# A change to a kernel

A Trainium2 kernel in Tile. Each change is traced through the code before it is run; then its result is given, and at the end why.

## The inputs

From the reference program:

~~~python
D_MODEL = 1024
BATCH = 1
SEQ = 2048
DEPTH = 1
DEC_BATCH = 1
DEC_SEQ = 2048
PAST_LEN = 128
N_MEM = 256
HEAD_DIM = 64
D_HYENA = 512
D_CONF = 256
D_XATTN = 256
N_XHEADS = D_XATTN // HEAD_DIM
D_MIX = D_HYENA + D_CONF + D_XATTN
SHORT_K = 3
CONF_K = 31
FILT_BANDS = 16
FILT_EMB = 1 + 2 * FILT_BANDS
FILT_HIDDEN = 64
DECAY_TARGET = 1e-2
FAST_DECAY_PCT = 0.3
SLOW_DECAY_PCT = 1.5
EPS = 1e-6
P_HY_U = 3 * D_HYENA
P_HY_G = D_HYENA
P_CF_GLU = 2 * D_CONF
P_CF_G = D_CONF
P_XA_Q = D_XATTN
P_XA_G = D_XATTN
D_IN = P_HY_U + P_HY_G + P_CF_GLU + P_CF_G + P_XA_Q + P_XA_G
SPLITS = (P_HY_U,
          P_HY_U + P_HY_G,
          P_HY_U + P_HY_G + P_CF_GLU,
          P_HY_U + P_HY_G + P_CF_GLU + P_CF_G,
          P_HY_U + P_HY_G + P_CF_GLU + P_CF_G + P_XA_Q)
kernel_name = "hybrid_hyena_conformer_memattn_encoder"
_drawn_inputs = setup_inputs
def setup_inputs(seed: int = 0) -> dict:
    key = jax.random.key(seed)
    ks = iter(jax.random.split(key, 40))
    def nrm(shape, scale):
        return jax.random.normal(next(ks), shape, jnp.float32) * scale
    def gain(shape):
        return 1.0 + nrm(shape, 0.02)
    return {
        "x_prompt": nrm((BATCH, SEQ, D_MODEL), 1.0),
        "x_sample": nrm((DEC_BATCH, DEC_SEQ, D_MODEL), 1.0),
        "mem_prompt": nrm((BATCH, N_MEM, D_MODEL), 1.0),
        "mem_sample": nrm((DEC_BATCH, N_MEM, D_MODEL), 1.0),
        "norm_g": gain((DEPTH, D_MODEL)),
        "mem_norm_g": gain((DEPTH, D_MODEL)),
        "w_in": nrm((DEPTH, D_MODEL, D_IN), D_MODEL ** -0.5),
        "hy_short_w": nrm((DEPTH, SHORT_K, P_HY_U), SHORT_K ** -0.5),
        "hy_short_b": nrm((DEPTH, P_HY_U), 0.01),
        "hy_f_w1": nrm((DEPTH, FILT_EMB, FILT_HIDDEN), FILT_EMB ** -0.5),
        "hy_f_b1": nrm((DEPTH, FILT_HIDDEN), 0.1),
        "hy_f_fr1": 1.0 + nrm((DEPTH, FILT_HIDDEN), 0.05),
        "hy_f_w2": nrm((DEPTH, FILT_HIDDEN, FILT_HIDDEN), FILT_HIDDEN ** -0.5),
        "hy_f_b2": nrm((DEPTH, FILT_HIDDEN), 0.1),
        "hy_f_fr2": 1.0 + nrm((DEPTH, FILT_HIDDEN), 0.05),
        "hy_f_w3": nrm((DEPTH, FILT_HIDDEN, FILT_HIDDEN), FILT_HIDDEN ** -0.5),
        "hy_f_b3": nrm((DEPTH, FILT_HIDDEN), 0.1),
        "hy_f_fr3": 1.0 + nrm((DEPTH, FILT_HIDDEN), 0.05),
        "hy_f_w4": nrm((DEPTH, FILT_HIDDEN, 2 * D_HYENA), 0.03 * FILT_HIDDEN ** -0.5),
        "hy_skip": nrm((DEPTH, D_HYENA), 0.1),
        "cf_dw_w": nrm((DEPTH, CONF_K, D_CONF), CONF_K ** -0.5),
        "cf_dw_b": nrm((DEPTH, D_CONF), 0.01),
        "cf_ln_g": gain((DEPTH, D_CONF)),
        "cf_ln_b": nrm((DEPTH, D_CONF), 0.01),
        "xa_w_kv": nrm((DEPTH, D_MODEL, 2 * D_XATTN), D_MODEL ** -0.5),
        "w_out": nrm((DEPTH, D_MIX, D_MODEL), D_MIX ** -0.5),
        "final_g": gain((D_MODEL,)),
    }
def setup_inputs(seed=0):
    import zlib
    import numpy as np
    out = dict(_drawn_inputs(seed))
    spreads = {}
    factors = {'norm_g': 8.0,
     'mem_norm_g': 64.0,
     'hy_short_b': 25.333,
     'hy_f_b1': 3.551,
     'hy_f_fr1': 8.0,
     'hy_f_fr2': 8.0,
     'hy_f_fr3': 8.0,
     'cf_dw_b': 64.0,
     'cf_ln_g': 64.0,
     'cf_ln_b': 64.0,
     'final_g': 7.837}
    for name, (base, spread) in spreads.items():
        noise = np.random.default_rng([zlib.crc32(name.encode()), seed]).standard_normal(out[name].shape)
        drawn = base * np.exp(spread * noise) if base else spread * noise
        out[name] = __import__('jax').numpy.asarray(drawn.astype(out[name].dtype))
    for name, factor in factors.items():
        out[name] = (out[name] * factor).astype(out[name].dtype)
    return out
~~~

## The kernel

This version passes the check below. Parts that the changes do not touch are left out, as marked.

~~~python
import math
from collections import deque
from contextlib import ExitStack
import numpy as np
import concourse.bass as bass
import concourse.tile as tile
from concourse import mybir
from concourse._compat import with_exitstack
F32 = mybir.dt.float32
F32R = mybir.dt.float32r
BF16 = mybir.dt.bfloat16
AF = mybir.ActivationFunctionType
ALU = mybir.AluOpType
AX = mybir.AxisListType
P = 128
L = 2048
D = 1024
KC = D // P
NB = 4
TB = 512
EPS = 1e-6
CK = 31
CH = CK // 2
MAGIC = 12582912.0
C1, C2, C3 = 6.28125, 0.0019350051879882812, 3.0199159819e-07
PI_SAFE = 3.1415925
COL_X0, COL_X1, COL_V, COL_ZH = 0, 512, 1024, 1536
COL_CV, COL_CG, COL_ZC, COL_Q, COL_ZX = 2048, 2304, 2560, 2816, 3072
def _tables():
# ... lines 30 to 47 left out
    k1 = np.arange(64)
    phi = 2 * np.pi * ((m[:32, :, None] * k1[None, None, :]) % 4096) / 4096
    c, sn = np.cos(phi), np.sin(phi)
    t1 = np.zeros((2, 2, 32, 32, 2, 2, 64))
# ... lines 52 to 56 left out
    ct, st = c.transpose(2, 1, 0) / 4096, sn.transpose(2, 1, 0) / 4096
    t4[0, :, :, 0], t4[1, :, :, 0] = ct, -st
    t4[0, :, :, 1], t4[1, :, :, 1] = st, ct
    kk = np.arange(32)
    ph = 2 * np.pi * ((m[:, :, None] * kk[None, None, :]) % 4096) / 4096
    tf = np.zeros((2, 64, 32, 2, 2, 32))
    for q in range(2):
        tf[q, :, :, q, 0], tf[q, :, :, q, 1] = np.cos(ph)[:, q::2], -np.sin(ph)[:, q::2]
        tf[q, :, :, q, 1, 0] = ((-1.0) ** n1)[:, None]
    psi = 2 * np.pi * ((n2[:, None] * n2[None, :]) % 64) / 64
    cp, sp = np.cos(psi), np.sin(psi)
    def s2(cc, ss):
        return np.block([[cc, -ss], [ss, cc]])
    def s3(cc, ss):
        return np.block([[cc, ss], [-ss, cc]])
    cpr, spr = cp[:, ::-1], sp[:, ::-1]
    kz = s2(cp, sp)
    kz[64:] = 0
    th = 2 * np.pi * n2[:, None] / 128
    kh = np.zeros((128, 128))
    kh[64:, :64] = np.cos(th) * cp - np.sin(th) * sp
    kh[64:, 64:] = -np.cos(th) * sp - np.sin(th) * cp
    stab = np.stack([s2(cp, sp), s2(cpr, spr), s3(cp.T, sp.T), s3(cpr.T, spr.T), kz, kh], axis=1)
    out = {
        "zt": zt.reshape(66, L), "negt": negt, "delta": np.tile(deltas[None], (128, 1)),
        "t1": t1.reshape(128, 32, 256), "t4": t4.reshape(128, 64, 64), "tf": tf.reshape(128, 32, 128),
        "stab": stab, "ident": np.eye(128),
    }
    return {k: np.ascontiguousarray(v, dtype=f32) for k, v in out.items()}
@with_exitstack
def kernel_body(ctx: ExitStack, tc: tile.TileContext, a: dict):
    nc = tc.nc
    LEAD, BR, FR, PF = 8, 7, 1.0, 0
    AQ = 22
    NBT, F5, F2, ML, LP, HB = 6, 2, 3, 0, 1, 4
    PS = bass.MemoryType.PSUM
    xs = (a["x_prompt"], a["x_sample"])
    mems = (a["mem_prompt"], a["mem_sample"])
    outs = (a["y0"], a["y1"])
    dram = ctx.enter_context(tc.tile_pool(name="dram", bufs=1, space=bass.MemoryType.DRAM))
    HD = [[dram.tile([P, L + 2 * CH], F32, name=f"hd{g}{c}") for c in range(2)] for g in range(2)]
    SZ = [[dram.tile([P, L], F32, name=f"sz{g}{c}") for c in range(2)] for g in range(2)]
    QS = [[dram.tile([2, 64, 2, L], F32R, name=f"qs{g}{c}") for c in range(2)] for g in range(2)]
    ZX = [[dram.tile([P, L], F32, name=f"zx{g}{c}") for c in range(2)] for g in range(2)]
    KB = [dram.tile([P, 2048], F32R, name=f"kb{g}") for g in range(2)]
    VT = [dram.tile([P, 1536], F32R, name=f"vt{g}") for g in range(2)]
    YN = [[dram.tile([P, L], F32, name=f"yn{g}{c}") for c in range(2)] for g in range(2)]
    UU = dram.tile([32, 4, P, 2, 2, 32], F32, name="uu")
    GG = dram.tile([32, 4, P, 2, 64], F32, name="gg")
    XF = dram.tile([64, 2, 33, 512], F32, name="xf")
    X1 = dram.tile([64, 2, 65, 512], F32, name="x1d")
    AA = dram.tile([64, 2, 65, 512], F32, name="aa")
    const = ctx.enter_context(tc.tile_pool(name="const", bufs=1))
    tiny = ctx.enter_context(tc.tile_pool(reuse_waits="tile", name="tiny", bufs=4))
    ident = const.tile([P, P], F32, name="ident")
    va = const.tile([P, 70], F32, name="va")
    vb = const.tile([P, 68], F32, name="vb")
    nc.gpsimd.dma_start(ident, a["ident"])
    nc.gpsimd.dma_start(va, a["va"])
    ones = const.tile([P, P], F32R, name="ones")
    one = const.tile([P, 1], F32, name="one")
    nc.gpsimd.memset(one, 1.0 / 256)
    nc.scalar.copy(ones, one.broadcast_to([P, P]))
    wf = const.tile([P, 384], F32, name="wf")
    dk = const.tile([P, TB + 32], F32, name="dk")
    eps = const.tile([P, 1], F32, name="eps")
    nc.gpsimd.memset(eps, EPS)
    mhalf = const.tile([P, 1], F32, name="mhalf")
    nc.gpsimd.memset(mhalf, -0.5)
    cnt = [0]
    def nm(s):
        cnt[0] += 1
        return f"{s}_{cnt[0]}"
    def psum(c, **tags):
        pools = {t: c.enter_context(tc.tile_pool(reuse_waits="tile", name=nm("ps" + t), bufs=b, space=PS)) for t, b in tags.items()}
        def mk(t):
            return lambda: pools[t].tile([P, TB], F32, tag=t, name=nm(t))
        return [mk(t) for t in tags]
    bgq, fq = deque(), deque()
    def bg(n, q=bgq):
        for _ in range(min(n, len(q))):
            q.popleft()()
    def split(hi, lo, src, sub_eng=None):
        nc.scalar.copy(hi, src)
        (sub_eng or nc.gpsimd).tensor_tensor(lo, src, hi.bitcast(F32), op=ALU.subtract)
    def rstd_of(src, junk):
        ss = tiny.tile([P, 1], F32, tag="ss", name=nm("ss"))
        nc.scalar.activation(junk, src, AF.Square, accum_out=ss)
        nc.vector.tensor_scalar(ss, ss, 1.0 / D, EPS, op0=ALU.mult, op1=ALU.add)
        nc.gpsimd.tensor_tensor(ss, ss, mhalf, op=ALU.pow)
        return ss
    def parts(tp, u):
        for s in range(2):
            r, ro = slice(64 * s, 64 * s + 64), slice(64 - 64 * s, 128 - 64 * s)
            nc.scalar.copy(u[s][r, :], tp[r, :])
            nc.vector.tensor_tensor(u[s][ro, :], tp[r, :], u[s][r, :].bitcast(F32), op=ALU.subtract)
    with ExitStack() as c1:
        pj, tr, ms = psum(c1, pj=2, tr=2, ms=4)
        xtp = c1.enter_context(tc.tile_pool(reuse_waits="tile", name="xtp", bufs=4))
        bigp = c1.enter_context(tc.tile_pool(reuse_waits="tile", name="bigp", bufs=3))
        wp = c1.enter_context(tc.tile_pool(reuse_waits="tile", name="wp", bufs=8))
        smp = c1.enter_context(tc.tile_pool(reuse_waits="tile", name="smp", bufs=6))
        bgp = c1.enter_context(tc.tile_pool(reuse_waits="tile", name="bgp", bufs=2))
        def big(n=2048, dt=F32):
            return bigp.tile([P, n], dt, tag="big", name=nm("big"))
        def sm(n=TB, dt=F32):
            return smp.tile([P, n], dt, tag="sm", name=nm("sm"))
        def bt(n=TB, dt=F32):
            return bgp.tile([P, n], dt, tag="bg", name=nm("bg"), bufs=NBT)
        def ft(n=TB):
            return bgp.tile([P, n], F32, tag=f"f{n}", name=nm("f"), bufs=F5 if n == TB else F2)
        def cf_background(g):
            def start(st, b, c):
                hb = bt(TB + 2 * CH)
                nc.sync.dma_start(hb, HD[g][c][:, b * TB:b * TB + TB + 2 * CH])
                acc = bt()
                nc.gpsimd.tensor_scalar(acc, hb[:, 0:TB], vb[:, c:c + 1], vb[:, 62 + c:63 + c],
                                        op0=ALU.mult, op1=ALU.add)
                st["h", c], st["a", c] = hb, acc
            def tap(st, c, k):
                nc.vector.scalar_tensor_tensor(
                    st["a", c], st["h", c][:, k:k + TB], vb[:, 2 * k + c:2 * k + c + 1], st["a", c],
                    op0=ALU.mult, op1=ALU.add)
            def mean(src, tmp):
                mp, hi, lo = ms(), bt(TB, F32R), bt(TB, F32R)
                nc.gpsimd.tensor_tensor(tmp, src[0], src[1], op=ALU.add)
                split(hi, lo, tmp)
                nc.tensor.matmul(mp, ones, hi, start=True, stop=False)
                nc.tensor.matmul(mp, ones, lo, start=False, stop=True)
                return mp
            def center(st):
                mp = mean([st["a", c] for c in range(2)], st["h", 0][:, 0:TB])
                for c in range(2):
                    nc.vector.tensor_tensor(st["a", c], st["a", c], mp, op=ALU.subtract)
            def var(st):
                for c in range(2):
                    st["q", c] = st["h", c][:, 0:TB]
                    nc.scalar.activation(st["q", c], st["a", c], AF.Square)
                vp = mean([st["q", c] for c in range(2)], st["q", 1])
                nc.scalar.activation(st["q", 0], vp, AF.Sqrt, bias=eps)
            def norm(st):
                nc.vector.reciprocal(st["q", 0], st["q", 0])
            def fin(st, c):
                acc = st["a", c]
                nc.gpsimd.tensor_tensor(acc, acc, st["q", 0], op=ALU.mult)
                nc.scalar.activation(acc, acc, AF.Silu, bias=vb[:, 66 + c:67 + c], scale=vb[:, 64 + c:65 + c])
            def outp(st, b, c):
                z = st["q", 1 - c]
                nc.sync.dma_start(z, SZ[g][c][:, b * TB:(b + 1) * TB])
                acc = st["a", c]
                nc.gpsimd.tensor_tensor(acc, acc, z, op=ALU.mult)
                nc.sync.dma_start(YN[g][c][:, b * TB:(b + 1) * TB], acc)
            for b in range(NB):
                st = {}
                for c in range(2):
                    bgq.append(lambda st=st, b=b, c=c: start(st, b, c))
                for k in range(1, CK):
                    for c in range(2):
                        bgq.append(lambda st=st, c=c, k=k: tap(st, c, k))
                for f in (center, var, norm):
                    bgq.append(lambda st=st, f=f: f(st))
                bgq.append(lambda st=st, b=b: (fin(st, 0), fin(st, 1)))
                bgq.append(lambda st=st, b=b: (outp(st, b, 0), outp(st, b, 1)))
        def filter_background():
            fb = big(2048, F32R)
            w4h, w4l, h2h, h2l = (fb[:, i * TB:(i + 1) * TB] for i in range(4))
            def start():
                raw = ft()
                nc.sync.dma_start(raw, a["wf"][:, 384:896])
                split(w4h, w4l, raw)
                nc.sync.dma_start(wf, a["wf"][:, 0:384])
                nc.sync.dma_start(dk[:, 0:TB], a["delta"])
                nc.sync.dma_start(dk[:, TB:TB + 32], a["negt"])
                for t in (h2h, h2l):
                    nc.scalar.activation(t, dk[:, 0:TB], AF.Copy, scale=0.0)
            fw = (wf[0:66, 0:128], wf[:, 128:256], wf[:, 256:384])
            W = 256
            def mlp(st, b, ly):
                if ly == 0:
                    st["h"] = ft(W)
                    nc.sync.dma_start(st["h"][0:66, :], a["zt"][:, b * W:(b + 1) * W])
                h, rows = st["h"], 66 if ly == 0 else P
                ps = ms()
                nc.tensor.matmul(ps[:, 0:W], fw[ly], h[0:rows, :], start=True, stop=True)
                y = ft(W)
                nc.vector.tensor_scalar(y, ps[:, 0:W], va[:, 64 + 2 * ly:65 + 2 * ly], va[:, 65 + 2 * ly:66 + 2 * ly],
                                        op0=ALU.add, op1=ALU.mult)
                k = h
                nc.gpsimd.tensor_scalar(k, y, 1.0 / (2 * math.pi), MAGIC, op0=ALU.mult, op1=ALU.add)
                nc.gpsimd.tensor_scalar(k, k, -MAGIC, 1.0, op0=ALU.add, op1=ALU.mult)
                for cst in (C1, C2, C3):
                    nc.vector.scalar_tensor_tensor(y, k, -cst, y, op0=ALU.mult, op1=ALU.add)
                nc.gpsimd.tensor_scalar(y, y, PI_SAFE, -PI_SAFE, op0=ALU.min, op1=ALU.max)
                if ly < 2:
                    nc.scalar.activation(y, y, AF.Sin)
                    st["h"] = y
                else:
                    nc.scalar.activation(y, y, AF.Sin)
                    for q in range(2):
                        r = slice(q * 64, (q + 1) * 64)
                        hv = [t.rearrange("p (n j) -> p n j", j=64)[r, :, q * 32:(q + 1) * 32] for t in (h2h, h2l)]
                        split(hv[0], hv[1], y[r, :].rearrange("p (n j) -> p n j", n=8))
            def taps(st, b, n):
                n2p = b * 4 + n
                if n % 2 == 0:
                    st["tf"] = ft(W)
                    nc.sync.dma_start(st["tf"], a["tf"][:, n2p:n2p + 2, :].rearrange("p n k -> p (n k)"))
                pw, hs = ms(), slice(n * P, (n + 1) * P)
                nc.tensor.matmul(pw, h2h[:, hs], w4h, start=True, stop=False)
                nc.tensor.matmul(pw, h2h[:, hs], w4l, start=False, stop=False)
                nc.tensor.matmul(pw, h2l[:, hs], w4h, start=False, stop=True)
                fl = ft()
                nc.scalar.activation(fl, dk[:, 0:TB], AF.Exp, scale=dk[:, TB + n2p:TB + n2p + 1])
                nc.vector.tensor_tensor(fl, pw, fl, op=ALU.mult)
                if n2p == 0:
                    sk = ft()
                    nc.sync.dma_start(sk[0:1, 0:TB], a["hy_skip"])
                    nc.gpsimd.memset(fl[32:33, :], 0.0)
                    nc.vector.tensor_tensor(fl[0:1, :], fl[0:1, :], sk[0:1, 0:TB], op=ALU.add)
                px = ms()
                nc.tensor.matmul(px, st["tf"][:, (n % 2) * P:(n % 2 + 1) * P], fl, start=True, stop=True)
                nc.scalar.copy(fl, px)
                nc.sync.dma_start(XF[2 * n2p:2 * n2p + 2, :, 0:32, :].rearrange("n r k c -> (n r) k c"), fl)
            fq.append(start)
            for b in range(8):
                st = {}
                for ly in range(3):
                    fq.append(lambda st=st, b=b, ly=ly: mlp(st, b, ly))
                for n in range(4):
                    fq.append(lambda st=st, b=b, n=n: taps(st, b, n))
        xt = {}
        def normed(xb, src, rows_, g0):
            sq, ss = [], tiny.tile([P, 2], F32, tag="ss2", name=nm("ss"))
            acc = tiny.tile([P, 4], F32, tag="ss4", name=nm("acc"))
            for j in range(4):
                sq.append(bt())
                nc.sync.dma_start(sq[j], rows_[j // 2 * P:(j // 2 + 1) * P, j % 2 * TB:(j % 2 + 1) * TB])
                nc.scalar.activation(sq[j], sq[j], AF.Square, accum_out=acc[:, j:j + 1])
            for k in range(0, KC, 4):
                nc.sync.dma_start(xb[:, k:k + 4, :], src[:, k:k + 4, :])
            nc.vector.tensor_tensor(ss, acc[:, 0:4:2], acc[:, 1:4:2], op=ALU.add)
            nc.vector.tensor_scalar(ss, ss, 1.0 / D / 65536, EPS / 65536, op0=ALU.mult, op1=ALU.add)
            nc.gpsimd.tensor_tensor(ss, ss, mhalf.broadcast_to([P, 2]), op=ALU.pow)
            r = ms()[:, 0:256]
            for t in range(2):
                dg = sq[0][:, t * P:(t + 1) * P]
                nc.vector.tensor_scalar(dg, ident, ss[:, t:t + 1], None, op0=ALU.mult)
                nc.tensor.matmul(r[:, t * P:(t + 1) * P], ones.bitcast(F32), dg, start=True, stop=True)
            for k in range(KC):
                nc.vector.scalar_tensor_tensor(xb[:, k, :], xb[:, k, :], va[:, g0 + k:g0 + k + 1], r,
                                               op0=ALU.mult, op1=ALU.mult)
        def load_x(g, tb, mid=None):
            xn = []
            for h in range(2):
                if h and mid:
                    mid()
                xn.append(big().rearrange("p (k t) -> p k t", k=KC))
                normed(xn[h], a["xt"][g, tb, h], xs[g][0, tb * TB + h * 256:tb * TB + (h + 1) * 256, :], 0)
            return xn
        def build_xt(tb, xn):
            xh = xtp.tile([P, KC, TB], F32R, tag="xh", name=nm("xh"))
            xl = xtp.tile([P, KC, TB], F32R, tag="xl", name=nm("xl"))
            for h in range(2):
                hs = slice(h * 256, (h + 1) * 256)
                for k in range(0, KC, 4):
                    ks = slice(k, k + 4)
                    nc.scalar.copy(xh[:, ks, hs], xn[h][:, ks, :])
                    (nc.gpsimd if k < LP else nc.vector).tensor_tensor(
                        xl[:, ks, hs], xn[h][:, ks, :], xh[:, ks, hs].bitcast(F32), op=ALU.subtract)
            xt[tb] = (xh, xl)
        def load_w(col, first=False):
            r = []
            for h in range(2):
                raw = sm()
                nc.sync.dma_start(raw, a["win"][col // P, :, h * 512:(h + 1) * 512])
                for q in range(2):
                    hi = wp.tile([P, 256], F32R, tag="whi", name=nm("whi"))
                    lo = wp.tile([P, 256], F32R, tag="wlo", name=nm("wlo"))
                    split(hi, lo, raw[:, q * 256:(q + 1) * 256], sub_eng=nc.vector if first and q else None)
                    r.append((hi, lo))
            return r
        def proj(w, tb, n=TB):
            ps = pj()
            xh, xl = xt[tb]
            for t0 in range(0, TB, n):
                ts_ = slice(t0, t0 + n)
                for k in range(KC):
                    hi, lo = (t[:, (k % 2) * P:(k % 2 + 1) * P] for t in w[k // 2])
                    nc.tensor.matmul(ps[:, ts_], hi, xh[:, k, ts_], start=k == 0, stop=False)
                    nc.tensor.matmul(ps[:, ts_], hi, xl[:, k, ts_], start=False, stop=False)
                    nc.tensor.matmul(ps[:, ts_], lo, xh[:, k, ts_], start=False, stop=k == KC - 1)
            return ps
        LAG = 64
        def hy_conv(st, ps, ch, tb, dst=None):
            pt = sm(578)
            if tb == 0:
# ... lines 353 to 369 left out
        def scatter(pm, tok, n):
            return pm.rearrange("p (b a) -> p a b", a=32)[:, tok // 64:(tok + n) // 64, :]
        def rows(ap):
            return ap.rearrange("p (a b) -> p a b", b=64)
        def perm_out(pm, dst, ch, g):
            nc.sync.dma_start(dst[:, ch, :, g, :].rearrange("n c t -> c n t"), pm.rearrange("p (n t) -> p n t", t=64))
        def gate(u, tb, cv):
            out, o, e = cv
            v = scatter(u, tb * TB - LAG + o, e - o)
            nc.gpsimd.tensor_tensor(v, v, out, op=ALU.mult)
        def hy_u(g, i):
            st = {}
            def x1(tb, ps):
                if tb == 0:
                    st["u"] = big()
                hy_conv(st, ps, 4 + i, tb, st["u"])
            def v(tb, ps):
                gate(st["u"], tb, hy_conv(st, ps, 8 + i, tb))
                if tb == NB - 1:
                    for s in range(2):
                        nc.sync.dma_start(UU[:, i, :, s, g, :].rearrange("n c t -> c n t"),
                                          st["u"].rearrange("p (n s t) -> p n s t", s=2, t=32)[:, :, s, :])
            return [(COL_X1 + i * P, x1), (COL_V + i * P, v)]
        def hy_g(g, i):
            st = {}
            def z(tb, ps):
                if tb == 0:
                    st["u"] = big()
                nc.scalar.activation(scatter(st["u"], tb * TB, TB), rows(ps), AF.Silu)
            def x0(tb, ps):
                gate(st["u"], tb, hy_conv(st, ps, i, tb))
                if tb == NB - 1:
                    perm_out(st["u"], GG, i, g)
            return [(COL_ZH + i * P, z), (COL_X0 + i * P, x0)]
        def cf(g, i, small):
            st = {}
            def gt(tb, ps):
                if tb == 0:
                    zt = sm(CH)
                    nc.gpsimd.memset(zt, 0.0)
                    nc.sync.dma_start(HD[g][i][:, 0:CH], zt)
                    nc.sync.dma_start(HD[g][i][:, L + CH:L + 2 * CH], zt)
                    if not small:
                        st["s"] = big()
                st[tb] = sm() if small else st["s"][:, tb * TB:(tb + 1) * TB]
                nc.scalar.activation(st[tb], ps, AF.Sigmoid)
            def cv(tb, ps):
                nc.vector.tensor_tensor(st[tb], ps, st[tb], op=ALU.mult)
                if small:
                    nc.sync.dma_start(HD[g][i][:, CH + tb * TB:CH + (tb + 1) * TB], st[tb])
                elif tb % 2:
                    ds_ = slice((tb - 1) * TB, (tb + 1) * TB)
                    nc.sync.dma_start(HD[g][i][:, CH + (tb - 1) * TB:CH + (tb + 1) * TB], st["s"][:, ds_])
            return [(COL_CG + i * P, gt), (COL_CV + i * P, cv)]
        def silu_out(dst, col):
            def f(tb, ps):
                z = sm()
                nc.scalar.activation(z, ps, AF.Silu)
                nc.sync.dma_start(dst[:, tb * TB:(tb + 1) * TB], z)
            return (col, f)
        def xa_q(g, i):
            def f(tb, ps):
                qh, ql = sm(TB, F32R), sm(TB, F32R)
                nc.scalar.activation(qh, ps, AF.Copy, scale=0.125)
                nc.vector.scalar_tensor_tensor(ql, ps, 0.125, qh.bitcast(F32), op0=ALU.mult, op1=ALU.subtract)
                for j, q in enumerate((qh, ql)):
                    nc.sync.dma_start(QS[g][i][j, :, :, tb * TB:(tb + 1) * TB].rearrange("r h t -> h r t").bitcast(F32),
                                      q.bitcast(F32))
            return (COL_Q + i * P, f)
        def kv_background():
            st = {}
            def norm(g):
                st["m", g] = big().rearrange("p (k t) -> p k t", k=KC)
                normed(st["m", g], a["mt"][g], mems[g][0], 8)
                st["p", g] = ms(), ms()
            def fetch(k):
                raw, wh, wl = sm(), bt(TB, F32R), bt(TB, F32R)
                nc.sync.dma_start(raw, a["xa_w_kv"][0, k * P:(k + 1) * P, :])
                split(wh, wl, raw)
                st["w", k] = wh, wl
            def accum(k):
                wh, wl = st["w", k]
                for g in range(2):
                    m = sm(TB, F32R)
                    mh, ml = m[:, 0:256], m[:, 256:512]
                    split(mh, ml, st["m", g][:, k, :], sub_eng=nc.vector)
                    for s, ps in enumerate(st["p", g]):
                        ss = slice(s * P, (s + 1) * P)
                        for j, (m_, w_) in enumerate(((mh, wh), (mh, wl), (ml, wh))):
                            nc.tensor.matmul(ps, m_[:, ss], w_, start=k == 0 and j == 0, stop=k == KC - 1 and j == 2)
            def store(g):
                kv = bt()
                vt = big(1536, F32R)
                vv = vt.rearrange("p (i j m x c) -> p i j m x c", i=2, j=2, m=2, x=3)
                nc.gpsimd.memset(vt.bitcast(F32), 0.0)
                for s, ps in enumerate(st["p", g]):
                    ss = slice(s * 256, (s + 1) * 256)
                    nc.scalar.copy(kv[:, ss], ps[:, 0:256])
                    split(vv[:, :, 0, s, 0:3:2, :], vv[:, :, 1, s, 0:3:2, :],
                          ps[:, 256:512].rearrange("p (i h c) -> p i h c", i=2, h=2), sub_eng=nc.vector)
                nc.sync.dma_start(VT[g].bitcast(F32), vt.bitcast(F32))
                pk = tr()
                for i in range(2):
                    for s in range(2):
                        nc.tensor.transpose(pk[:, i * 256 + s * P:i * 256 + (s + 1) * P],
                                            kv[:, s * 256 + i * P:s * 256 + (i + 1) * P], ident)
                kt = big(2048, F32R)
                kb = kt.rearrange("p (h q m) -> p h q m", h=4, q=2)
                for h in range(4):
                    r = slice(64 * (h % 2), 64 * (h % 2) + 64)
                    ro = slice(64 - 64 * (h % 2), 128 - 64 * (h % 2))
                    src = pk[r, (h // 2) * 256:(h // 2 + 1) * 256]
                    nc.scalar.copy(kb[r, h, 0, :], src)
                    nc.scalar.copy(kb[ro, h, 0, :], src)
                    nc.vector.tensor_tensor(kb[0:64, h, 1, :], src, kb[r, h, 0, :].bitcast(F32), op=ALU.subtract)
                    nc.gpsimd.memset(kb[64:128, h, 1, :].bitcast(F32), 0.0)
                nc.sync.dma_start(KB[g].bitcast(F32), kt.bitcast(F32))
            bgq.append(lambda: norm(0))
            bgq.append(lambda: (norm(1), fetch(0)))
            for k in range(KC):
                bgq.append(lambda k=k: (fetch(k + 1) if k < KC - 1 else None, accum(k)))
            for g in range(2):
                bgq.append(lambda g=g: store(g))
        def a_background():
            st = [{} for _ in range(LEAD)]
            def load(n):
                st[n]["u"] = bt().rearrange("p (k t) -> p k t", k=4)
                nc.sync.dma_start(st[n]["u"], UU[n].rearrange("k c s g t -> c k (s g t)"))
                t1, tt = ft(256), bt(TB, F32R)
                nc.sync.dma_start(t1, a["t1"][:, n, :])
                st[n]["t"] = tt[:, 0:256], tt[:, 256:512]
                split(*st[n]["t"], t1)
            def trans(n):
                tp = tr()
                for k in range(4):
                    nc.tensor.transpose(tp[:, k * P:(k + 1) * P], st[n]["u"][:, k, :], ident)
                st[n]["x"] = bt(TB, F32R), bt(TB, F32R)
                parts(tp, st[n]["x"])
            def mult(n, s):
                px, xo = ms(), ft()
                for j, t in enumerate(st[n]["t"]):
                    nc.tensor.matmul(px, t[:, s * P:(s + 1) * P], st[n]["x"][s], start=j == 0, stop=j == 1)
                (nc.scalar.copy if s else nc.vector.tensor_copy)(xo, px)
                nc.sync.dma_start(X1[2 * n + s, :, 0:64, :], xo)
            bgq.append(lambda: load(0))
            for n in range(LEAD):
                bgq.append(lambda n=n: (trans(n), load(n + 1) if n + 1 < LEAD else None))
                for s in range(2):
                    bgq.append(lambda n=n, s=s: mult(n, s))
        QUEUE = {(0, 0): [kv_background], (0, 4): [lambda: cf_background(0)], (1, 0): [filter_background],
                 (1, 4): [lambda: cf_background(1)],
                 (1, AQ): [a_background]}
        due = [0.0, 0.0]
        def background(rate, frate):
            for j, (r, q) in enumerate(((rate, bgq), (frate, fq))):
                due[j] += r
                bg(int(due[j]), q)
                due[j] -= int(due[j])
        seq = []
        for g in range(2):
            ch = [cf(g, 0, g == 0)] if g == 0 else [[c] for c in cf(g, 0, False)]
            ch += [[c] for c in cf(g, 1, False)]
            ch += [[silu_out(SZ[g][i], COL_ZC + i * P)] for i in range(2)]
            ch += [[c] for i in range(4) for c in hy_u(g, i)]
            ch += [[c] for i in range(4) for c in hy_g(g, i)]
            xa = [c for i in range(2) for c in (silu_out(ZX[g][i], COL_ZX + i * P), xa_q(g, i))]
            ch += [[xa[0]], [xa[1]], xa[2:4]] if g == 0 else [[c] for c in xa]
            seq += [(g, n, cs) for n, cs in enumerate(ch)]
        ready = {}
        def prefetch(idx):
            if idx < len(seq) and idx not in ready:
                ready[idx] = [load_w(col, idx == 0) for col, _ in seq[idx][2]]
        xn = load_x(0, 0, lambda: prefetch(0))
        n = 0
        for idx, (g, n_, cs) in enumerate(seq):
            if n_ == 0:
                n = 0
            if True:
                first, last = idx == 0, g == 0 and (idx + 1 == len(seq) or seq[idx + 1][0] == 1)
                prefetch(idx)
                ws = ready.pop(idx)
                if first:
                    nc.scalar.dma_start(vb, a["vb"])
                    build_xt(0, xn)
                    xn = load_x(0, 1)
                for tb in range(NB):
                    if first and tb > 0:
                        build_xt(tb, xn)
                        xn = load_x(0, tb + 1) if tb < NB - 1 else None
                    for w, (_, f) in zip(ws, cs):
                        f(tb, proj(w, tb, 256 if first and tb < HB else TB))
                    if last:
                        build_xt(tb, xn)
                        xn = load_x(1, tb + 1) if tb < NB - 1 else None
                    else:
                        background(BR * len(cs), FR)
                    if tb == 2 and not last and g == 0 and idx + 2 < len(seq) and seq[idx + 2][0] == 1:
                        xn = load_x(1, 0)
                    if tb == PF:
                        prefetch(idx + 1)
                n += len(cs)
                for f in QUEUE.get((g, n - 1 if g else n - 2), ()):
                    f()
        bg(len(fq), fq)
        bg(len(bgq))
    wop = ctx.enter_context(tc.tile_pool(reuse_waits="tile", name="wop", bufs=1))
    wo = [[wop.tile([P, D], F32R, name=f"wo{j}{k}") for k in range(KC)] for j in range(2)]
    woh, wol = wo
    ynp = wop.tile([P, 4, 2, L], F32, name="ynp")
    with ExitStack() as c2:
        ms, tr, pa, po_ = psum(c2, ms=2, tr=3, pa=2, po=1)
        sp = c2.enter_context(tc.tile_pool(reuse_waits="tile", name="sp2", bufs=2))
        def tl_(tag, bufs, n=TB, dt=F32):
            return sp.tile([P, n], dt, tag=tag, name=nm(tag), bufs=bufs)
        def t_in():
            return tl_("in", 10)
        def t_out():
            return tl_("o", 5)
        kvs = {}
        def load_kv(g):
            kt, vt = ((woh[0:2], (woh[3], wol[4])), (wol[0:2], wol[2:4]))[g]
            for i in range(2):
                nc.gpsimd.dma_start(kt[i], KB[g][:, i * 1024:(i + 1) * 1024])
                nc.gpsimd.dma_start(vt[i][:, 0:768], VT[g][:, i * 768:(i + 1) * 768])
            kvs[g] = ([t.rearrange("p (h q m) -> p h q m", h=2, q=2) for t in kt],
                      [t[:, 0:768].rearrange("p (j m c) -> p j m c", j=2, m=2) for t in vt])
        qn = [0]
        def queries(g, i, tb):
            qt = (woh[2], wol[5])[qn[0] % 2]
            qn[0] += 1
            nc.gpsimd.dma_start(qt.rearrange("p (h t) -> p h t", h=2),
                                QS[g][i][:, :, :, tb * TB:(tb + 1) * TB].rearrange("q r h t -> (q r) h t"))
            return qt
        pn = [0]
        pts = ((wol[6], wol[7]), (woh[4], woh[5]), (woh[6], woh[7]), (wol[0], wol[1]), (wol[2], wol[3]))
        def attention(g, i, tb, qy):
# ... lines 606 to 610 left out
            for u in range(2):
                pth, ptl = (x.rearrange("p (k t) -> p k t", k=4) for x in pts[pn[0] % (5 if pn[0] < 10 else 3)])
                pn[0] += 1
                for t in range(2):
                    sc = ms()
                    for h in range(2):
                        q0 = h * TB + u * 256 + t * P
                        for j in range(2):
                            nc.tensor.matmul(sc[:, h * 256:(h + 1) * 256], qt[:, q0:q0 + P], kb[i][:, h, j, :],
                                             start=j == 0, stop=j == 1)
                    mx = tiny.tile([P, 2], F32, tag="mx", name=nm("mx"))
                    se = tiny.tile([P, 2], F32, tag="se", name=nm("se"))
                    nc.vector.tensor_reduce(mx, sc.rearrange("p (h m) -> p h m", h=2), axis=AX.X, op=ALU.max,
                                            negate=True)
                    e = ynp[:, en // 2, en % 2, (2 * u + t) * TB:(2 * u + t + 1) * TB]
                    for h in range(2):
                        nc.scalar.activation(e[:, h * 256:(h + 1) * 256], sc[:, h * 256:(h + 1) * 256], AF.Exp,
                                             bias=mx[:, h:h + 1], accum_out=se[:, h:h + 1])
                    nc.vector.reciprocal(se, se)
                    ev = e.rearrange("p (h m) -> p h m", h=2)
                    nc.gpsimd.tensor_tensor(ev, ev, se.unsqueeze(2).broadcast_to([P, 2, 256]), op=ALU.mult)
                    tp = tr()
                    for k in range(4):
# ... lines 634 to 637 left out
                for n in range(12):
                    h, m, j = n // 6, n // 3 % 2, n % 3
                    nc.tensor.matmul(o[:, u * 256:(u + 1) * 256], vt[i][:, j // 2, m, 64 * h:64 * h + P],
                                     (pth, ptl, pth)[j][:, 2 * h + m, :], start=n == 0, stop=n == 11)
            nc.vector.tensor_tensor(ynp[:, 2 + i, g, tb * TB:(tb + 1) * TB], o, y, op=ALU.mult)
            if tb == NB - 1:
                nc.sync.dma_start(ynp[:, en // 2, en % 2, :], YN[en % 2][en // 2])
        def stage_a(n):
            u4 = t_in().rearrange("p (k t) -> p k t", k=4)
            (nc.gpsimd if n < LEAD + 2 else nc.sync).dma_start(u4, UU[n].rearrange("k c s g t -> c k (s g t)"))
            t1 = tl_("t1", 4, 256)
            (nc.gpsimd if n < LEAD + 2 else nc.sync).dma_start(t1, a["t1"][:, n, :])
            th, tl = tl_("th", 2, 256, F32R), tl_("tl", 2, 256, F32R)
            split(th, tl, t1)
            tp = tr()
            for k in range(4):
                nc.tensor.transpose(tp[:, k * P:(k + 1) * P], u4[:, k, :], ident)
            x = tl_("k0", 3, TB, F32R), tl_("k1", 3, TB, F32R)
            parts(tp, x)
            for s in range(2):
                ss = slice(s * P, (s + 1) * P)
                px = pa()
                nc.tensor.matmul(px, th[:, ss], x[s], start=True, stop=False)
                nc.tensor.matmul(px, tl[:, ss], x[s], start=False, stop=True)
                xo = tl_("us", 4)
                (nc.scalar.copy if s else nc.vector.tensor_copy)(xo, px)
                nc.scalar.dma_start(X1[2 * n + s, :, 0:64, :], xo)
# ... lines 665 to 677 left out
        def spectrum(x, t):
            pk = ms()
            nc.tensor.matmul(pk, stab[:, t, :], x, start=True, stop=True)
            kr, ki = tl_("k0", 3), tl_("k1", 3)
            nc.vector.tensor_copy(kr[0:64, :], pk[0:64, :])
            nc.vector.tensor_copy(kr[64:128, :], pk[0:64, :])
            nc.scalar.activation(ki[0:64, :], pk[64:128, :], AF.Copy, scale=-1.0)
            nc.vector.tensor_copy(ki[64:128, :], pk[64:128, :])
            return kr, ki
        def rows2(d, k, n):
            return d[:, :, k:k + n, :].rearrange("n r k c -> r n (k c)")
        def wo_load(k):
            for h in range(2):
                raw, hs = t_in(), slice(h * TB, (h + 1) * TB)
                nc.sync.dma_start(raw, a["w_out"][0, k * P:(k + 1) * P, hs])
                split(woh[k][:, hs], wol[k][:, hs], raw)
        def fetch(d, k):
            x = t_in()
            nc.sync.dma_start(x, rows2(d, k, 1))
            return x
        blocks = [(g, i, tb) for g in range(2) for i in range(2) for tb in range(NB)]
        def more_b(k):
            nonlocal nb
            for _ in range(k):
                if nb < 33:
                    stage_b(nb)
                    nb += 1
        def more_a(k):
            nonlocal na
            for _ in range(k):
                if na < 32:
                    stage_a(na)
                    na += 1
        stab = sp.tile([P, 6, P], F32, name="stab", bufs=1)
# ... lines 712 to 740 left out
    with ExitStack() as c3:
        ms, tr = psum(c3, ms=5, tr=3)
        sp = c3.enter_context(tc.tile_pool(reuse_waits="tile", name="sp3", bufs=2))
        fg = sp.tile([P, D], F32, name="fg", bufs=1)
        nc.sync.dma_start(fg, a["final_g"].rearrange("(o d) -> o d", o=1).broadcast_to([P, D]))
        ynv = ynp.rearrange("p c g (n1 n2) -> p (c g) n2 n1", n2=64)
        def tokens(x, g, n):
            return x[0, :, :].rearrange("(n1 n2) d -> n2 n1 d", n2=64)[2 * n:2 * n + 2]
        for n in range(32):
            g4 = sp.tile([P, 4, P], F32, tag="g4", name=nm("g4"))
            nc.sync.dma_start(g4, GG[n].rearrange("k c g t -> c k (g t)"))
            t4 = sp.tile([P, 2, 64], F32, tag="t4", name=nm("t4"))
            nc.sync.dma_start(t4, a["t4"][:, 2 * n:2 * n + 2, :])
            at = sp.tile([P, 2, TB], F32, tag="at", name=nm("at"))
            for s in range(2):
                nc.sync.dma_start(at[:, s, :], AA[2 * n + s, :, 0:64, :])
            xr = sp.tile([P, D], F32, tag="xr", name=nm("xr"), bufs=3)
            for g in range(2):
                nc.sync.dma_start(xr[g * 64:(g + 1) * 64, :], tokens(xs[g], g, n))
            yc = tr().rearrange("p (k g s t) -> p k g s t", k=4, g=2, s=2)
            for k in range(4):
                for s in range(2):
                    nc.tensor.matmul(yc[:, k, :, s, :], at[:, s, k * P:(k + 1) * P], t4[:, s, :], start=True, stop=True)
            mf = sp.tile([P, TB], F32, tag="mf", name=nm("mf"))
            nc.vector.tensor_tensor(mf, yc.rearrange("p k g s t -> p (k g s t)"), g4.rearrange("p k t -> p (k t)"),
                                    op=ALU.mult)
            mh = sp.tile([P, 8, P], F32R, tag="mh", name=nm("mh"))
            ml = sp.tile([P, 8, P], F32R, tag="ml", name=nm("ml"))
# ... lines 769 to 772 left out
            for h in range(2):
                po = ms()
                hs = slice(h * 512, (h + 1) * 512)
                for i, k in enumerate((4, 5, 6, 7, 0, 1, 2, 3)):
                    nc.tensor.matmul(po, mh[:, k, :], woh[k][:, hs], start=i == 0, stop=False)
                    nc.tensor.matmul(po, mh[:, k, :], wol[k][:, hs], start=False, stop=False)
                    nc.tensor.matmul(po, ml[:, k, :], woh[k][:, hs], start=False, stop=i == 7)
                nc.vector.tensor_tensor(xr[:, hs], xr[:, hs], po, op=ALU.add)
            junk = sp.tile([P, D], BF16, tag="junk", name=nm("junk"))
            rs = rstd_of(xr, junk)
            nc.vector.scalar_tensor_tensor(xr, xr, rs, fg, op0=ALU.mult, op1=ALU.mult)
            for g in range(2):
                nc.scalar.dma_start(tokens(outs[g], g, n), xr[g * 64:(g + 1) * 64, :])
def _layout(a):
    def cols(v):
        return v.reshape(-1, P).T
    def twice(v):
        return np.concatenate([v.reshape(64, 1)] * 2, axis=0)
    va = [cols(a[k]) for k in ("norm_g", "mem_norm_g", "hy_short_w", "hy_short_b")]
# ... lines 792 to 794 left out
    for h in range(2):
# ... lines 796 to 799 left out
        wf[r, 384:896] = a["hy_f_w4"][0][:, h * 512:(h + 1) * 512]
    win = a["w_in"][0].reshape(KC, P, -1, P).transpose(2, 1, 0, 3).reshape(-1, P, D)
    xt = np.stack([a[k][0].reshape(NB, 2, 256, KC, P).transpose(0, 1, 4, 3, 2) for k in ("x_prompt", "x_sample")])
    mt = np.stack([a[k][0].reshape(256, KC, P).transpose(2, 1, 0) for k in ("mem_prompt", "mem_sample")])
    return {"xt": xt, "mt": mt, "va": np.concatenate(va, axis=1), "vb": np.concatenate(vb, axis=1), "wf": wf, "win": win}
_INS = ["x_prompt", "x_sample", "mem_prompt", "mem_sample", "hy_skip", "xa_w_kv", "w_out", "final_g"]
def kernel(**inputs):
# ... lines 807 to 810 left out
    for name, v in [(n, inputs[n]) for n in _INS] + list(_tables().items()) + list(_layout(inputs).items()):
        v = np.ascontiguousarray(v)
        arrays[f"in_{name}_dram"] = v
        aps[name] = nc.dram_tensor(f"in_{name}_dram", v.shape, mybir.dt.from_np(v.dtype), kind="ExternalInput").ap()
    for i in range(2):
        aps[f"y{i}"] = nc.dram_tensor(f"out_{i}_dram", (1, L, D), F32, kind="ExternalOutput").ap()
# ... lines 817 to 821 left out
~~~

## The check

Each version is built for the chip and then run in the instruction-level simulator with its race detector on. The run must end, and the outputs must be finite and agree with the reference within bounds. A version can fail by a data race, a semaphore race, a deadlock, NaN or inf, wrong values, a read of memory that it has not written, or a refusal by the build. The simulator fills memory that was never written with NaN and refuses most reads of bytes that still belong to an earlier tile. Tile gives a tile its slot at its first write; tiles of one tag take their slots in the order in which the code first writes them, while other ready work may be reordered; a deadlock over slots is found when the kernel is built.

## Change 1, to the kernel above

~~~diff
--- before.py
+++ after.py
@@ -87,7 +87,7 @@
 def kernel_body(ctx: ExitStack, tc: tile.TileContext, a: dict):
     nc = tc.nc
     LEAD, BR, FR, PF = 8, 7, 1.0, 0
-    AQ = 22
+    AQ, FQ = 15, 16
     NBT, F5, F2, ML, LP, HB = 6, 2, 3, 0, 1, 4
     PS = bass.MemoryType.PSUM
     xs = (a["x_prompt"], a["x_sample"])
@@ -107,7 +107,7 @@
     X1 = dram.tile([64, 2, 65, 512], F32, name="x1d")
     AA = dram.tile([64, 2, 65, 512], F32, name="aa")
     const = ctx.enter_context(tc.tile_pool(name="const", bufs=1))
-    tiny = ctx.enter_context(tc.tile_pool(reuse_waits="tile", name="tiny", bufs=4))
+    tiny = ctx.enter_context(tc.tile_pool(reuse_waits="tile", name="tiny", bufs=2))
     ident = const.tile([P, P], F32, name="ident")
     va = const.tile([P, 70], F32, name="va")
     vb = const.tile([P, 68], F32, name="vb")
@@ -139,8 +139,8 @@
     def split(hi, lo, src, sub_eng=None):
         nc.scalar.copy(hi, src)
         (sub_eng or nc.gpsimd).tensor_tensor(lo, src, hi.bitcast(F32), op=ALU.subtract)
-    def rstd_of(src, junk):
-        ss = tiny.tile([P, 1], F32, tag="ss", name=nm("ss"))
+    def rstd_of(pool, src, junk):
+        ss = pool.tile([P, 1], F32, tag="ss", name=nm("ss"))
         nc.scalar.activation(junk, src, AF.Square, accum_out=ss)
         nc.vector.tensor_scalar(ss, ss, 1.0 / D, EPS, op0=ALU.mult, op1=ALU.add)
         nc.gpsimd.tensor_tensor(ss, ss, mhalf, op=ALU.pow)
@@ -164,7 +164,7 @@
         def bt(n=TB, dt=F32):
             return bgp.tile([P, n], dt, tag="bg", name=nm("bg"), bufs=NBT)
         def ft(n=TB):
-            return bgp.tile([P, n], F32, tag=f"f{n}", name=nm("f"), bufs=F5 if n == TB else F2)
+            return bt(n)
         def cf_background(g):
             def start(st, b, c):
                 hb = bt(TB + 2 * CH)
@@ -218,7 +218,7 @@
                 bgq.append(lambda st=st, b=b: (fin(st, 0), fin(st, 1)))
                 bgq.append(lambda st=st, b=b: (outp(st, b, 0), outp(st, b, 1)))
         def filter_background():
-            fb = big(2048, F32R)
+            fb = bgp.tile([P, 4 * TB], F32R, name="fb", bufs=1)
             w4h, w4l, h2h, h2l = (fb[:, i * TB:(i + 1) * TB] for i in range(4))
             def start():
                 raw = ft()
@@ -516,7 +516,7 @@
                 bgq.append(lambda n=n: (trans(n), load(n + 1) if n + 1 < LEAD else None))
                 for s in range(2):
                     bgq.append(lambda n=n, s=s: mult(n, s))
-        QUEUE = {(0, 0): [kv_background], (0, 4): [lambda: cf_background(0)], (1, 0): [filter_background],
+        QUEUE = {(0, 0): [kv_background], (0, 4): [lambda: cf_background(0)], (0, FQ): [filter_background],
                  (1, 4): [lambda: cf_background(1)],
                  (1, AQ): [a_background]}
         due = [0.0, 0.0]
@@ -618,8 +618,8 @@
                         for j in range(2):
                             nc.tensor.matmul(sc[:, h * 256:(h + 1) * 256], qt[:, q0:q0 + P], kb[i][:, h, j, :],
                                              start=j == 0, stop=j == 1)
-                    mx = tiny.tile([P, 2], F32, tag="mx", name=nm("mx"))
-                    se = tiny.tile([P, 2], F32, tag="se", name=nm("se"))
+                    mx = tl_("mx", 4, 2)
+                    se = tl_("se", 4, 2)
                     nc.vector.tensor_reduce(mx, sc.rearrange("p (h m) -> p h m", h=2), axis=AX.X, op=ALU.max,
                                             negate=True)
                     e = ynp[:, en // 2, en % 2, (2 * u + t) * TB:(2 * u + t + 1) * TB]
@@ -779,7 +779,7 @@
                     nc.tensor.matmul(po, ml[:, k, :], woh[k][:, hs], start=False, stop=i == 7)
                 nc.vector.tensor_tensor(xr[:, hs], xr[:, hs], po, op=ALU.add)
             junk = sp.tile([P, D], BF16, tag="junk", name=nm("junk"))
-            rs = rstd_of(xr, junk)
+            rs = rstd_of(sp, xr, junk)
             nc.vector.scalar_tensor_tensor(xr, xr, rs, fg, op0=ALU.mult, op1=ALU.mult)
             for g in range(2):
                 nc.scalar.dma_start(tokens(outs[g], g, n), xr[g * 64:(g + 1) * 64, :])
~~~

### Trace

**Step 1. The diff, hunk by hunk.**
- `AQ, FQ = 15, 16`: moves the trigger of `a_background` to key (1, 15) and adds a trigger constant for the filter.
- `tiny` goes from 4 to 2 slots per tag (tags `ss2`, `ss4`).
- `rstd_of(pool, src, junk)`: tag `ss` now comes from the caller's pool.
- `ft(n)` returns `bt(n)`: the tags `f512` (5 slots) and `f256` (2 slots) vanish, and their tiles go to tag `bg`, `bufs=NBT` = 6.
- `fb` moves from tag `big` to its own tag `fb` in `bgp`, one slot.
- `QUEUE`: `filter_background` moves from (1, 0) to (0, 16).
- `mx`, `se` move to the phase-2 pool through `tl_`, 4 slots each, shape [P, 2].
- The one call of `rstd_of` passes `sp`.

**Step 2. When each background runs.** The key is `n - 1 if g else n - 2`, taken after `n += len(cs)`. For g = 0, idx 0 gives n = 2, idx 1 to 22 give n = 3 to 24, and idx 23 (two columns, `last`) gives n = 26.
- `kv_background` is queued after idx 0. It has 2 + 8 + 2 = 12 items, and the rate is 7 per tb for one column, so it drains in idx 1.
- `cf_background(0)` is queued at n = 6 (idx 4). Per block it has 2 starts, 60 taps, 3 functions, 1 `fin` item and 1 `outp` item: 67, so 268 over four blocks. At 28 per idx it ends in the tenth one, idx 14.
- `filter_background` is queued at n = 18 (idx 16). It does not meet `cf_background(0)`.

**Step 3. When does the filter end?** `fq` holds 1 + 8 × 7 = 57 items, and `FR` = 1.0 pops one per tb. Idx 17 to 22 pop 6 × 4 = 24. Idx 23 takes the `if last:` arm and pops none. For g = 1, `n` is reset and every entry has one column, so columns 1 to 5 pop 20, giving 44. At n = 5 the key is (1, 4), and `cf_background(1)` is queued with 13 filter items left. The two queues overlap from column 6 on.

**Step 4. Tiles of tag `bg` that must coexist while both run.** Question: are six slots enough? `start` makes `hb` and `acc` for c = 0 and 1, so h0, h1, a0 and a1 are live. All four live on into `var`: `tmp` in `center` is `st["h", 0][:, 0:TB]`, and `var` writes both h tiles and reads both a tiles.
- Filter `mlp` beside them: `h` and `y` make 6. This fits.
- Filter `taps` beside them: `st["tf"]` and `fl` make 6. The extra `sk` belongs to n2p = 0, long past. This fits.
- `mean` in `center`: `bt(TB, F32R), bt(TB, F32R)` adds hi and lo, which is 6 with no filter tile live. Any filter tile kept between two items would make 7.

**Step 5. The exact trip.** In `cf_background(1)`, `center` of b = 0 is item 2 + 60 + 1 = 63. Columns 6 and 7 pop 56, and tb = 0 of column 8 pops items 57 to 63, so `center` is the last of those. `background` serves `bgq` before `fq`, so the filter has then popped 44 + 8 = 52. Item 1 is `start`, and the next 51 are seven whole blocks (49) plus two more: `mlp` of b = 7 with ly = 0 and ly = 1. The last of these ends with `st["h"] = y`, so that y (call it y1) is kept for ly = 2, which is item 53, traced after `center`.

Occupants of tag `bg` as `center` opens: h0, h1, a0, a1, y1. Hi takes the sixth slot by `nc.scalar.copy(hi, src)`. Lo needs a seventh.

**Step 6. Can any of the six be given back before lo is first written?**
- hi: the instruction that first writes lo, `tensor_tensor(lo, src, hi.bitcast(F32), ...)`, reads hi, and so does a matmul. It cannot be released before lo has a slot.
- h0: it is `src` of that same instruction.
- a0, a1: they are written by `tensor_tensor(st["a", c], st["a", c], mp, ...)`, and `mp` is complete only after `matmul(mp, ones, lo, ...)`.
- h1: `var` writes it with the square of a1, which waits for the centred a1, hence for lo.
- y1: could item 53 run early? Its matmul reads y1 and may be ready, but y1 is also `k` there: `nc.gpsimd.tensor_scalar(k, y, ...)` needs the new `y = ft(W)`. That tile has tag `bg` and comes after lo in code order. Its first write cannot go before lo's, so y1 is held until lo is placed.

Every release waits on lo and lo waits on a release. That is a closed cycle over slots, independent of the order of other ready work. With the former tags, y1 lay in `f256` and lo had the sixth `bg` slot.

**Step 7. Is anything earlier met first?** `kv_background` runs without filter or cf tiles, as before, and its use of `bg` is unchanged. `load_x(1, 0)` at idx 22 and the loads of idx 23 run `normed`: sq[0] stays live, while sq[1] to sq[3] each end at their square. With one kept filter tile that peaks at 3. Before column 8 of g = 1 only starts and taps run on the cf side, so the peak is 6. Nothing here fails.

**Step 8. `a_background` at (1, 15).** It is queued after n = 16. `cf_background(1)` ends in its tenth column, n = 15, so the two do not overlap. In `load(n + 1)` the live tiles are the old `tt`, two x tiles, and the new u, t1 and tt: 6. In `mult` they are two x tiles, the old tt, the new u, the new tt and xo: 6. This fits exactly.

**Step 9. `fb`.** Its slot is 4 × 512 × 4 = 8192 bytes. The removed tags held 5 × 2048 + 2 × 1024 = 12288 bytes, so phase 1 shrinks. `h2h` and `h2l` are written by `start` (Copy with scale 0.0 from the loaded `dk`) before any `taps`. `big` loses one long-lived user.

**Step 10. Small tiles.** `ss2` and `ss4` with two slots: each `normed` holds one of each and finishes with them itself, so two suffice. `tl_("mx", 4, 2)` gives [P, 2] F32 with the same four slots, written by `tensor_reduce` before the Exp bias reads it. `se` is written by `accum_out` before `reciprocal`. `ss` from `sp` has two slots, one per n, released after the scaling of `xr`. All the small tiles are in SBUF and legal for their engines. The space growth is tiny.

**Step 11. Weighing.** The small-tile moves, `fb` and the new `AQ` close. The merge of `ft` into `bg`, together with the overlap of filter and second convolution background, needs seven tiles in six slots at `center` of block 0, g = 1, column 8. The cycle is certain on every schedule. The forecast is a slot deadlock, found when the kernel is built.

Verdict before the run: it deadlocks (chance of passing: 4 in 100).

### Result

The version deadlocked.

~~~text
DeadlockException: Deadlock detected!
Tile bg_1055_7021 (needed by I-7024, InstTensorTensor from kernel.py::141) is waiting for a slot of tag 'bg' of pool 'bgp' (bufs=6); all of that tag's slots are held by bg_1049_6971, bg_1054_7020, bg_984_6566, bg_985_6568, bg_986_6570, bg_987_6572.
Tile ms_1582_10474 (needed by I-10475, InstMatmult from kernel.py::619) is waiting for a slot of tag 'ms' of pool 'psms_1557' (bufs=2); all of that tag's slots are held by ms_1574_10424, ms_1578_10443.
If the tiles on a line above must be live at the same time, raise bufs= for their tag or give some of them another tag.
  line 817, in kernel: with tile.TileContext(nc, schedule_with_timeline_sim=True) as tc:
~~~

## Trying a fix

Step 5 found this fault. Waiting `bg_1055_7021` is lo; `bg_984` to `bg_987` are the h and a tiles, `bg_1049` is y1, `bg_1054` is hi. The `ms` line is likely downstream, phase 2 waiting on phase-1 memory. The filter must end before that `center`.

~~~diff
--- before.py
+++ after.py
@@ -88,5 +88,5 @@
     nc = tc.nc
     LEAD, BR, FR, PF = 8, 7, 1.0, 0
-    AQ, FQ = 15, 16
+    AQ, FQ = 15, 14
     NBT, F5, F2, ML, LP, HB = 6, 2, 3, 0, 1, 4
     PS = bass.MemoryType.PSUM
~~~

The first convolution ends inside idx 14, so the filter can start there. It pops 32 items in g = 0 and 20 by column 5, and ends in column 7, before `center` in column 8. Columns 6 and 7 peak at six. A seventh slot would cost about 2170 bytes; the removed tags held only 7168 (`F5` = 2, `F2` = 3), so space is tight already. The main risk is a second fault behind the `ms` line. Chance of passing: 86 in 100.

The patched version passed the check.

The patched version passed, so with the filter ended in column 7 the rest of the change gets by; it was not run on a chip. The patch cures the fault and keeps the merge, giving up only the later start. "The filter must end before that `center`" is too strong: a tag of its own for the kept tile would cure the slot count too, if space for it were found. The fix rests on counts: `FQ` = 15 would leave a `st["tf"]` alive at `center`.

## Why change 1 failed

The deciding rule is the stated one: a tile gets its slot at its first write, and tiles of one tag are first written in code order. So the kept layer 1 tile cannot be freed early: its last use as `k` waits for the next `ft(W)`, which comes after `lo` in tag `bg`. Before the change that tile lay in tag `f256`, outside `bg`, so the two queues could overlap with six `bg` slots.

On a chip. The build stops while the instructions are being ordered, so no program exists and nothing reaches a chip.

The trace in hindsight. The forecast was right, and by the real cause. Steps 4 to 6 decided it: 44 + 8 = 52 filter items and item 63 for `center` recount correctly.

Steps 1 and 9 are false on the removed tags. The kernel sets `F5, F2` = 2, 3, so `f512` had 2 slots and `f256` had 3. They held 2 × 2048 + 3 × 1024 = 7168 bytes, not 12288. Beside the 8192 bytes of `fb`, `bgp` grows by 1024 bytes and does not shrink. The slip does not touch the forecast, since both tags are gone either way.

The patched version changes `FQ` alone. Its pass therefore bears out the closings of steps 8 to 10 for this check, with `AQ` = 15, `fb` and the small tiles kept, though not the space figure in step 9. The trace did not mention the second waiting tag, `ms`. That wait is gone with the first, so it was a consequence and not a fault of its own.

To carry over. When tiles with their own tags are merged into a shared tag, count the live tiles at the exact trip where independently paced queues meet, including tiles kept between queue items. Then check whether each holder can be released before the waiting tile's first write.
